# A change to a kernel

A Trainium2 kernel in raw Bass for eight cores. Each change is traced through the code before it is run; then its result is given, and at the end why.

## The inputs

From the reference program:

~~~python
D_MODEL = 2048
BATCH = 1
SEQ = 512
DEPTH = 1
DEC_BATCH = 1
DEC_SEQ = 64
PAST_LEN = 1024
CHUNK = 64
N_HEADS = D_MODEL // 256
HEAD_DIM = 128
D_ATTN = N_HEADS * HEAD_DIM
D_CONV = D_MODEL // 2
CONV_WIDTH = 31
Q_BLOCK = 128
EPS = 1e-6
D_IN = 4 * D_ATTN + N_HEADS + 3 * D_CONV + 2 * D_MODEL
kernel_name = "fox_conformer_gated_hybrid_stream_step"
_drawn_inputs = setup_inputs
def setup_inputs(seed: int = 0) -> dict:
    key = jax.random.key(seed)
    ks = jax.random.split(key, 24)
    n = jax.random.normal
    D = D_MODEL
    return {
        "x_prompt": n(ks[0], (BATCH, SEQ, D), jnp.float32),
        "x_sample": n(ks[1], (DEC_BATCH, DEC_SEQ, D), jnp.float32),
        "c_prompt": n(ks[2], (BATCH, D), jnp.float32),
        "c_sample": n(ks[3], (DEC_BATCH, D), jnp.float32),
        "cache_k": n(ks[4], (DEPTH, DEC_BATCH, PAST_LEN, N_HEADS, HEAD_DIM), jnp.float32),
        "cache_v": n(ks[5], (DEPTH, DEC_BATCH, PAST_LEN, N_HEADS, HEAD_DIM), jnp.float32),
        "cache_logf": jax.nn.log_sigmoid(3.0 + 0.5 * n(ks[6], (DEPTH, DEC_BATCH, PAST_LEN, N_HEADS), jnp.float32)),
        "state_conv": 0.5 * n(ks[7], (DEPTH, DEC_BATCH, CONV_WIDTH - 1, D_CONV), jnp.float32),
        "w_ada": 0.3 * D ** -0.5 * n(ks[8], (DEPTH, D, 3 * D), jnp.float32),
        "b_ada": 0.02 * n(ks[9], (DEPTH, 3 * D), jnp.float32),
        "norm_g": 1.0 + 0.05 * n(ks[10], (DEPTH, D), jnp.float32),
        "w_in": D ** -0.5 * n(ks[11], (DEPTH, D, D_IN), jnp.float32),
        "b_f": 3.0 + 0.5 * n(ks[12], (DEPTH, N_HEADS), jnp.float32),
        "q_norm_g": 1.0 + 0.05 * n(ks[13], (DEPTH, HEAD_DIM), jnp.float32),
        "k_norm_g": 1.0 + 0.05 * n(ks[14], (DEPTH, HEAD_DIM), jnp.float32),
        "conv_w": CONV_WIDTH ** -0.5 * n(ks[15], (DEPTH, CONV_WIDTH, D_CONV), jnp.float32),
        "conv_b": 0.02 * n(ks[16], (DEPTH, D_CONV), jnp.float32),
        "conv_ln_g": 1.0 + 0.05 * n(ks[17], (DEPTH, D_CONV), jnp.float32),
        "conv_ln_b": 0.02 * n(ks[18], (DEPTH, D_CONV), jnp.float32),
        "w_oa": D_ATTN ** -0.5 * n(ks[19], (DEPTH, D_ATTN, D), jnp.float32),
        "w_ob": D_CONV ** -0.5 * n(ks[20], (DEPTH, D_CONV, D), jnp.float32),
        "w_out": D ** -0.5 * n(ks[21], (DEPTH, D, D), jnp.float32),
    }
def setup_inputs(seed=0):
    import zlib
    import numpy as np
    out = dict(_drawn_inputs(seed))
    spreads = {}
    factors = {'cache_k': 8.0,
     'cache_v': 8.0,
     'cache_logf': 8.0,
     'state_conv': 3.671,
     'q_norm_g': 8.0,
     'conv_b': 8.0,
     'conv_ln_g': 27.187,
     'conv_ln_b': 64.0}
    for name, (base, spread) in spreads.items():
        noise = np.random.default_rng([zlib.crc32(name.encode()), seed]).standard_normal(out[name].shape)
        drawn = base * np.exp(spread * noise) if base else spread * noise
        out[name] = __import__('jax').numpy.asarray(drawn.astype(out[name].dtype))
    for name, factor in factors.items():
        out[name] = (out[name] * factor).astype(out[name].dtype)
    return out
~~~

## The kernel

This version passes the check below. Parts that the changes do not touch are left out, as marked.

~~~python
from contextlib import ExitStack
import concourse.bass as bass
from concourse import mybir
F32 = mybir.dt.float32
F32R = mybir.dt.float32r
ACT = mybir.ActivationFunctionType
ALU = mybir.AluOpType
AX = mybir.AxisListType
P = 128
D = 2048
KT = D // P
H = 8
DA = H * P
SEQ, NEW, PAST = 512, 64, 1024
# ... lines 15 to 17 left out
WIN = 512
# ... lines 19 to 23 left out
ST = WIN // P
CT = PAST // P
SHARED = WIN - NEW
PAST0 = PAST - SHARED
KEYS = WIN + PAST0
KEY_T = (KEYS + P - 1) // P
# ... lines 30 to 36 left out
UW = 1024
RING = 12
PARTS = 8
LANDED = RING - 4
LEAD_M = 4
LEAD_G = 4
LEAD = PARTS - 1
CW = 512
CK = UW // CW
HC = CW // P
PIECES = KT // CK
HEADS0 = 3
KV0 = 2 * HEADS0 + 1
KV0_W = KV0 * P
# ... lines 51 to 56 stand in the diff
F_ROWS = 48
B_KV, B_TURN, B_SC, B_SS = 2, 3, 4, 7
B_AV = B_SC + 2
B_K3 = KV0 - 1
B_F = 6
def make_plan():
    stream = []
# ... lines 64 to 72 stand in the diff
    def chunk(name, c):
        return [("chunk", name, c, q) for q in range(PIECES)]
    def mixed(kv, own, n):
        out = []
        for i, u in enumerate(own):
            out.append(u)
            if i * n // len(own) != (i + 1) * n // len(own):
                out.append(next(gates))
            if kv and i % (len(own) // 2) == len(own) // 2 - 1:
                out.append(kv.pop(0))
# ... lines 83 to 100 left out
    def at(engine, n, *stage):
        stages[engine].setdefault(n, []).append(stage)
    def pe(n, us, *stage):
        at("pe", n, *stage)
        busy[n] += us
    def ended(n):
        return sum(busy[:n + 1])
    def begins(us, n):
        m = n + 1
        while m < len(stream) - 1 and ended(m - 1) < ended(n) + us:
            m += 1
        return m
    def follows(us, n):
        m = n
# ... lines 115 to 121 stand in the diff
    at("act", n, "forget_exp")
    n = begins(4, n)
    at("dve", n, "forget_log")
    n = follows(6, n)
    pe(n, 2, "forget_sums")
    at("dve", n + 1, "bias")
# ... lines 128 to 131 left out
    bias = follows(4, n)
# ... lines 133 to 236 left out
    for j in range(KT // HC):
# ... lines 238 to 246 left out
        at("dve", where["out", j, PIECES - 1] + 1, "residual", j)
    return stream, stages
STREAM, PLAN = make_plan()
STEPS = len(STREAM) + 2
RAW_ONLY = ("ada", "gate")
SPLIT = {}
for _n, _u in enumerate(STREAM):
    if _u[0] not in RAW_ONLY:
# ... lines 255 to 260 stand in the diff
_n = FIRST
for _s in range(FIRST - 1, len(STREAM)):
    AHEAD[_s] = []
    while _n < len(STREAM) and (_s < FIRST and _n < FIRST + LEAD or _s >= FIRST and _n <= _s + LANDED
                                 and SPLIT.get(_n, 0) <= len([u for u in SPLIT if u <= _s]) - 1 + (LEAD if _s < FIRST_M else LEAD_M)):
        AHEAD[_s].append(_n)
        _n += 1
TWO_BANKS = len([u for u in STREAM[:WHERE["kv", H - 1, 1, KT // KV_K - 1]] if u[0] == "chunk" and u[3] == 0])
GATES = [u for u in STREAM if u[0] == "gate"]
CHUNKS = [u[1:3] for u in STREAM if u[0] == "chunk" and u[3] == 0]
TURNED = [s[1:] for n in range(STEPS) for s in PLAN["pe"].get(n, []) if s[0] == "turn"]
LAST_M = WHERE["chunk", "mb", KT // HC - 1, PIECES - 1]
def multiplied(n):
    return SPLIT[n] + 1
def chunk_done(name, c):
    return multiplied(WHERE["chunk", name, c, PIECES - 1])
def build(nc, a, o):
    ctx = ExitStack()
    with ctx:
        top = [((nc.sbuf_base + 63) // 64) * 64]
        def room(nbytes):
            at = top[0]
            top[0] += (nbytes + 31) // 32 * 32
            return at
        def place(name, shape, at, dt=F32):
            return nc.alloc_sbuf_tensor_at(name, shape, dt, offset=at)
        def sb(name, shape, dt=F32):
            n = 4
            for s in shape[1:]:
                n *= s
            return place(name, shape, room(n), dt)
# ... lines 292 to 298 stand in the diff
        x_t = place("x_t", [P, KT, WIN], x_at)
        h_lo = place("h_lo", [P, KT, WIN], x_at, F32R)
        top_was, top[0] = top[0], h_at
        x_own = sb("x_own", [OWN, D])
        b_gate = sb("b_gate", [OWN, D])
# ... lines 304 to 307 left out
        mg = sb("mg", [OWN, CW])
        mg_a = sb("mg_a", [OWN, CW])
# ... lines 310 to 313 left out
        ones = sb("ones", [P, P])
# ... lines 315 to 317 left out
        after = sb("after", [P, P])
# ... lines 319 to 321 left out
        c_silu = sb("c_silu", [P, KT])
# ... lines 323 to 334 left out
        shift_c = sb("shift_c", [P, KT])
        shift_s = sb("shift_s", [P, KT])
        scale_c = sb("scale_c", [P, KT])
# ... lines 338 to 363 left out
        ada_acc = place("ada_acc", [P, 2, 2, CW], gate_at)
# ... lines 365 to 367 left out
        rstd_x = place("rstd_x", [P, WIN], kv_at + 16 * WIN)
# ... lines 369 to 380 left out
        wf = place("wf", [P, KT, 32 + F_ROWS], pt_at + 4 * KT * H, F32R)
# ... lines 382 to 384 left out
        kn = place("kn", [P, WIN], kn_at)
        sq = place("sq", [P, WIN], kn_at + 4 * WIN)
        sq_lo = place("sq_lo", [P, WIN], kn_at + 4 * WIN, F32R)
        sq_hi = sb("sq_hi", [P, WIN], F32R)
        sq_c = place("sq_c", [P, H, OWN], kn_at)
        m_sig = place("m_sig", [OWN, 2, D], head_at)
        assert head_at + 4 * 2 * D <= kn_at
        ps = ctx.enter_context(nc.psum_tensor("ps", [P, 8, 512], F32))
        def sem(name):
            return ctx.enter_context(nc.semaphore(name))
        first_in, const_in, mask_landed, state_in = sem("first_in"), sem("const_in"), sem("mask_landed"), sem("state_in")
# ... lines 396 to 408 stand in the diff
        gp_done, gn_done, g_window, g_hi_ready, g_ready = sem("gp_done"), sem("gn_done"), sem("g_window"), sem("g_hi_ready"), sem("g_ready")
        chunk_read, turned, turn_read = sem("chunk_read"), sem("turned"), sem("turn_read")
        q_squared, q_summed, q_rooted, nat_ready = sem("q_squared"), sem("q_summed"), sem("q_rooted"), sem("nat_ready")
        qn_ready, sig_ready = sem("qn_ready"), sem("sig_ready")
        kinv_ready = sem("kinv_ready")
        sq_ready, sq_lo_ready, ss_done, root_ready, k_normed, kn_ready = (
            sem(n) for n in ("sq_ready", "sq_lo_ready", "ss_done", "root_ready", "k_normed", "kn_ready"))
        kv_kept, sel_ready, past_landed, pastv_landed = sem("kv_kept"), sem("sel_ready"), sem("past_landed"), sem("pastv_landed")
        sc_done, max_ready, exp_done = sem("sc_done"), sem("max_ready"), sem("exp_done")
        inv_ready, tr_done, pt_ready, av_done = sem("inv_ready"), sem("tr_done"), sem("pt_ready"), sem("av_done")
        attended, u_ready, conv_done, conv_tap = sem("attended"), sem("u_ready"), sem("conv_done"), sem("conv_tap")
        tail_ready = sem("tail_ready")
        m_ready, ya_turned, ya_hi_ready, ya_lo_ready = sem("m_ready"), sem("ya_turned"), sem("ya_hi_ready"), sem("ya_lo_ready")
        logf_stored, conv_stored, k_stored, v_stored, y_stored = (
            sem(n) for n in ("logf_stored", "conv_stored", "k_stored", "v_stored", "y_stored"))
        late_in, gate_summed, gate_ready = sem("late_in"), sem("gate_summed"), sem("gate_ready")
        sum_done, centred, sqc_ready = sem("sum_done"), sem("centred"), sem("sqc_ready")
        ln_rooted, ln_scaled, ln_silued, yb_ready = sem("ln_rooted"), sem("ln_scaled"), sem("ln_silued"), sem("yb_ready")
        yb_hi_ready, yb_lo_ready = sem("yb_hi_ready"), sem("yb_lo_ready")
        m_evac, mg_ready, mg_turned, mg_hi_ready, mg_lo_ready, y_mult, y_ready = (
            sem(n) for n in ("m_evac", "mg_ready", "mg_turned", "mg_hi_ready", "mg_lo_ready", "y_mult", "y_ready"))
# ... lines 430 to 438 stand in the diff
        def merge_gates(b, c):
            return m_sig[:, b, CW * c:CW * (c + 1)] if c else (z_sig, nat)[b][0:OWN]
        def turn_done(*use):
            return TURNED.index(use) + 1
        OWN_ROWS = OWN0 - (ST - 1) * P
        CONSTS = 16 * 9
        @block.sync
        def _(sp):
# ... lines 447 to 459 stand in the diff
                    sp.wait_ge(w_used, multiplied(n))
            def stage(what, t):
                if what == "past_k" and t < H:
                    if t:
# ... lines 464 to 483 left out
                if what == "store_k":
# ... lines 485 to 487 left out
                    sp.dma_start(o["k"][t], kn[:, OWN0:WIN]).then_inc(k_stored, 16)
            for g in range(4):
                sp.dma_start(x_t[:, 4 * g:4 * g + 4], a["x"][:, 4 * g:4 * g + 4]).then_inc(x_landed[g], 16)
            for n in range(2):
                load_piece(n)
            for dst, name in ((b_ada, "b_ada"), (norm_g, "norm_g"), (wf_in, "w_f"), (qk_g, "qk_g"), (b_f, "b_f"),
                              (valid_t, "valid_t"), (valid_u, "valid_u"), (fresh, "fresh"), (sel_col, "sel_col")):
# ... lines 495 to 502 stand in the diff
                    for dst, name in ((ln_gb, "ln_gb"), (conv_w, "conv_w"), (ext, "state")):
                        sp.dma_start(dst[:], a[name]).then_inc(state_in, 16)
                if n == LAST_M + RING + 1:
                    for rows in ROW_PARTS:
# ... lines 507 to 509 left out
                for s in PLAN["sp"].get(n - RING, []):
# ... lines 511 to 521 left out
        def _(pool):
# ... lines 523 to 528 left out
            pool.memset(wf[:].bitcast(F32), 0.0).then_inc(wf_zeroed, 1)
            pool.wait_ge(pool_step, 4)
            pool.affine_select(out=ident[:], in_=ident[:], compare_op=ALU.not_equal, fill=1.0, base=0,
                               pattern=[[-1, P]], channel_multiplier=1).then_inc(masks_ready, 1)
            pool.affine_select(out=upto[:], in_=ones[:], compare_op=ALU.is_ge, fill=0.0, base=0,
                               pattern=[[1, P]], channel_multiplier=-1).then_inc(masks_ready, 1)
            pool.affine_select(out=after[:], in_=ones[:], compare_op=ALU.is_gt, fill=0.0, base=0,
# ... lines 536 to 564 stand in the diff
                for w in range(W + 1):
                    if w < W:
                        if w >= 2:
                            pool.wait_ge(conv_done, W * c + w - 1)
                        elif c:
                            pool.wait_ge(conv_done, W * c)
                        pool.tensor_tensor(taps[:, w % 2], ext[:, four, w:w + OWN], conv_w[:, four, w:w + 1].broadcast_to([P, HC, OWN]),
                                           ALU.mult).then_inc(conv_tap, 1)
                    if w:
                        pool.wait_ge(conv_tap, W * c + w)
                        if w > 1:
                            pool.wait_ge(conv_done, W * c + w - 1)
                        pool.tensor_tensor(acc[:] if w < W else cv[:, four], taps[:, (w - 1) % 2],
                                           acc[:] if w > 1 else conv_w[:, four, W:W + 1].broadcast_to([P, HC, OWN]), ALU.add).then_inc(conv_done, 1)
# ... lines 579 to 589 stand in the diff
                if k % 4 == 0:
                    act.wait_ge(x_landed[k // 4], 16)
                if k >= 4:
                    act.wait_ge(sqx_used, max(1, k - 4))
                act.activation(sq_x[:, k % 4], x_t[:, k], ACT.Square).then_inc(sqx_ready, 1)
            act.wait_ge(masks_ready, 4)
            act.wait_ge(x_summed, 1)
            act.activation(rstd_x[:], ps[:, B_SS], ACT.Sqrt, scale=1.0 / D, bias=eps_c[:]).then_inc(rms_root, 1)
            act.wait_ge(const_in, CONSTS)
            act.wait_ge(wf_zeroed, 1)
            act.activation(wf[:, :, 32:32 + H], wf_in[:], ACT.Copy).then_inc(wf_hi_ready, 1)
            act.wait_ge(zeroed, 2)
            act.wait_ge(gp_done, 1)
# ... lines 603 to 618 stand in the diff
            act.wait_ge(w_used, multiplied(KV0_PIECES[-1]))
            act.wait_ge(xn_ready, KT)
            for h in range(HEADS0):
                act.activation(kv_raw[:, h, 0], ps[:, 2 * h], ACT.Copy).then_inc(k0_kept, 1)
            def stage(what, *arg):
                if what == "forget_exp":
# ... lines 625 to 627 left out
                    act.activation(e_f[:], e_f[:], ACT.Exp, scale=-1.0).then_inc(f_act, 1)
                    act.wait_ge(f_act, 2)
                    act.activation(e_f[:], e_f[:], ACT.Ln, bias=ones[:, 0:1]).then_inc(f_act, 1)
# ... lines 631 to 661 left out
                if what == "keep_kv":
                    h, v = arg
                    first = h == HEADS0 and v == 0
# ... lines 665 to 687 left out
                if what == "exp":
# ... lines 689 to 693 left out
                    act.activation(probs[0:OWN], ps[0:OWN, B_SC:B_SC + 3].rearrange("p b n -> p (b n)")[:, 0:KEYS], ACT.Exp,
                                   bias=stat_neg[0:OWN], accum_out=stat_sum[0:OWN]).then_inc(exp_done, 1)
# ... lines 696 to 720 left out
                if what == "merged_high":
                    j, = arg
                    act.wait_ge(mg_turned, j + 1)
                    act.activation(mg_hi[:, HC * j:HC * (j + 1)].rearrange("p j q -> p (j q)"), ps[:, B_SC + j % 2, 0:HC * OWN], ACT.Copy).then_inc(mg_hi_ready, 1)
            for n in range(FIRST, STEPS):
                for s in PLAN["act"].get(n, []):
                    stage(*s)
                for m in AHEAD.get(n, []):
                    if m in SPLIT:
                        hi(m)
        @block.vector
        def _(dve):
            steps = [0]
            def step(ins):
                ins.then_inc(dve_step, 1)
# ... lines 736 to 744 stand in the diff
                dve.wait_ge(*slot_landed(n))
# ... lines 746 to 768 stand in the diff
                if g == 0:
                    dve.tensor_copy(f_rows[:], sums).then_inc(f_rows_ready, 1)
                else:
                    dve.wait_ge(f_rows_ready, g)
                    dve.tensor_tensor(f_rows[:], f_rows[:], sums, ALU.add).then_inc(f_rows_ready, 1)
            def mods(g):
                dve.wait_ge(mod_cols, g + 1)
                two = slice(2 * g, 2 * g + 2)
                dve.tensor_tensor(shift_c[:, two], ps[:, B_SS, 0:2], b_ada[:, g, 0:2], ALU.add).then_inc(mod_read, 1)
                dve.wait_ge(mod_read, g + 1)
                step(dve.tensor_scalar(shift_s[:, two], shift_c[:, two], fresh[:], None, ALU.mult))
                step(dve.scalar_tensor_tensor(out=scale_c[:, two], in0=ps[:, B_SS, 2:4], scalar=1.0, in1=b_ada[:, g, 2:4], op0=ALU.add, op1=ALU.add))
                dve.tensor_tensor(scale_c[:, two], scale_c[:, two], norm_g[:, two], ALU.mult).then_inc(mod_ready, 1)
            for k in range(1, KT):
                dve.wait_ge(sqx_ready, k + 1)
                if k > 1:
# ... lines 785 to 823 stand in the diff
                    dve.wait_ge(zf_ready, 1)
                    dve.sem_inc(turn_read, 1)
                if what == "forget_log":
                    dve.wait_ge(f_act, 3)
                    dve.scalar_tensor_tensor(out=logf[:], in0=z_f[:], scalar=0.0, in1=e_f[:], op0=ALU.min, op1=ALU.subtract).then_inc(logf_ready, 1)
                    dve.wait_ge(logf_ready, 1)
                    dve.tensor_tensor(logf[:], logf[:], valid_t[:], ALU.mult).then_inc(logf_ready, 1)
                if what == "bias":
                    dve.wait_ge(gn_done, 1)
                    dve.wait_ge(g_ready, 2)
                    dve.scalar_tensor_tensor(out=g_full[:, 0:SHARED], in0=ps[0:H, B_SC, 0:SHARED], scalar=-1.0, in1=g_full[:, PAST0:PAST],
                                             op0=ALU.mult, op1=ALU.add).then_inc(g_window, 1)
# ... lines 836 to 902 left out
                if what == "k_inverse":
                    t, half = arg
# ... lines 905 to 1009 left out
            for n in range(FIRST, STEPS):
# ... lines 1011 to 1015 left out
                if STREAM[min(n + LEAD_G, len(STREAM) - 1)][0] == "gate":
                    gate(n + LEAD_G)
        @block.tensor
        def _(pe):
            pe.wait_ge(masks_ready, 4)
            pe.wait_ge(first_in, 32)
            for tt in range(CT):
                for t2 in range(tt, CT):
                    mm = pe.matmul(ps[0:H, tt // 4, P * (tt % 4):P * (tt % 4 + 1)], logf_past[:, t2], ones[:] if t2 > tt else after[:],
                                   start=(t2 == tt), stop=(t2 == CT - 1))
            mm.then_inc(gp_done, 1)
# ... lines 1027 to 1080 stand in the diff
                turns[0] += 1
                if what == "f":
                    pe.wait_ge(f_rows_ready, GROUPS)
                    pe.wait_ge(v0_kept, 2)
                    for st in range(ST):
                        half, first = st // 2, P * (st % 2)
                        for m in range(2):
                            row = 32 * half + H * m
                            mm = pe.matmul(ps[:, B_TURN, H * st:H * (st + 1)], f_rows[:, first:first + P], ident[0:F_ROWS, row:row + H], start=(m == 0), stop=(m == 1))
                elif what == "v":
# ... lines 1091 to 1094 left out
                    for st in range(ST):
                        mm = pe.transpose(ps[:, B_TURN, P * st:P * (st + 1)], kv_raw[:, i % HEADS0, 1, P * st:P * (st + 1)], ident[:])
                else:
                    rows = EXT if what == "u" else OWN
                    pe.wait_ge(nat_ready, NATS.index((what, i)) + 1)
                    for j in range(HC):
                        mm = pe.transpose(ps[:, B_TURN, rows * j:rows * (j + 1)], nat[0:rows, P * j:P * (j + 1)], ident[0:rows, 0:rows])
                mm.then_inc(turned, 1)
            def channel_sum(src, m):
                for c in range(H):
                    mm = pe.matmul(ps[:, B_SS, 0:OWN], ones[:], src[:, c], start=(c == 0), stop=(c == H - 1))
                mm.then_inc(sum_done, 1)
# ... lines 1107 to 1112 stand in the diff
                    for tt in range(ST):
                        for t2 in range(tt + 1):
                            mm = pe.matmul(ps[0:H, B_SC, P * tt:P * (tt + 1)], logf[:, t2], ones[:] if t2 < tt else upto[:], start=(t2 == 0), stop=(t2 == tt))
                    mm.then_inc(gn_done, 1)
                if what == "k_sum":
                    t, = arg
                    pe.wait_ge(sq_lo_ready, t + 1)
                    if t == 0:
                        pe.wait_ge(f_rows_ready, GROUPS)
# ... lines 1122 to 1125 left out
                if what == "scores":
# ... lines 1127 to 1143 left out
                    for b, at, n in banks:
                        mm = pe.matmul(ps[0:OWN, b, 0:n], qn[:, t], past_k[:, at - WIN:at - WIN + n] if at else kn[:], start=False, stop=True)
                    mm.then_inc(sc_done, 1)
                if what == "turn_probs":
                    t, = arg
                    pe.wait_ge(exp_done, t + 1)
                    for j in range(KEY_T):
                        n = min(P, KEYS - P * j)
                        mm = pe.transpose(ps[0:n, B_SC + j // 6, OWN * (j % 6):OWN * (j % 6 + 1)], probs[0:OWN, P * j:P * j + n], ident[0:OWN, 0:OWN])
                    mm.then_inc(tr_done, 1)
                if what == "values":
# ... lines 1155 to 1158 left out
                    for j in range(KEY_T):
                        n = min(P, KEYS - P * j)
                        mm = pe.matmul(ps[0:OWN, B_AV, 0:P], p_t[0:n, j], v_tok[:, j] if j < ST else past_v[0:n, j - ST], start=(j == 0), stop=(j == KEY_T - 1))
                    mm.then_inc(av_done, 1)
                if what == "turn_attended":
                    pe.wait_ge(attended, H)
                    for j in range(H):
                        mm = pe.transpose(ps[:, B_SC + j // HC, OWN * (j % HC):OWN * (j % HC + 1)], y_a[0:OWN, P * j:P * (j + 1)], ident[0:OWN, 0:OWN])
# ... lines 1167 to 1182 left out
                if what == "turn_merged":
# ... lines 1184 to 1189 left out
                    for i in range(HC):
                        mm = pe.transpose(ps[:, B_SC + j % 2, OWN * i:OWN * (i + 1)], mg[:, P * i:P * (i + 1)], ident[0:OWN, 0:OWN])
                    mm.then_inc(mg_turned, 1)
            def piece(n):
                kind, *arg = STREAM[n]
                pe.wait_ge(lo_ready, SPLIT[n] - len(KV0_PIECES) + 1)
                if kind == "kv":
# ... lines 1197 to 1201 left out
                    for kk in range(KV_K):
                        k = KV_K * r + kk
                        for m, (w, x) in enumerate(keys_first(n)):
                            mm = pe.matmul(ps[:, B_KV], w[:, P * kk:P * (kk + 1)], x[:, k], start=(k == 0 and m == 0), stop=(k == KT - 1 and m == 2))
                if kind == "chunk":
                    name, c, q = arg
                    first = EXT0 if name in ("gl", "gg") else OWN0
# ... lines 1209 to 1217 left out
                    for kk in range(CK):
                        k = CK * q + kk
                        for m, (x, w) in enumerate(frames_first(n, (h_hi, h_lo))):
                            mm = pe.matmul(ps[0:WIN - first, chunk_bank(name, c)], x[:, k, first:WIN], w[:, CW * kk:CW * (kk + 1)],
                                           start=(k == 0 and m == 0), stop=(k == KT - 1 and m == 2))
                if kind in ("pa", "pb"):
# ... lines 1224 to 1233 left out
                    for kk in range(CK):
                        k = CK * r + kk
                        for m, (x, w) in enumerate(frames_first(n, (yb_hi, yb_lo) if b else (ya_hi, ya_lo))):
                            mm = pe.matmul(ps[0:OWN, 2 * (j % 2) + b], x[:, k], w[:, CW * kk:CW * (kk + 1)],
                                           start=(k == 0 and m == 0), stop=(k == H - 1 and m == 2))
                if kind == "out":
# ... lines 1240 to 1246 left out
                    for kk in range(CK):
                        k = CK * q + kk
                        for m, (x, w) in enumerate(frames_first(n, (mg_hi, mg_lo))):
                            mm = pe.matmul(ps[0:OWN, B_F + j % 2], x[:, k], w[:, CW * kk:CW * (kk + 1)],
# ... lines 1251 to 1260 left out
def kernel(**inp):
# ... lines 1262 to 1266 left out
    of, at = {}, 0
# ... lines 1268 to 1276 left out
    def weights(piece):
# ... lines 1278 to 1282 left out
        if kind == "gate":
            k, half = arg
# ... lines 1285 to 1294 left out
    kv0 = np.concatenate([of["kv"[v]][:, P * h:P * (h + 1)] for h in range(HEADS0 + 1) for v in range(2)][:KV0], 1)
# ... lines 1296 to 1315 left out
    for core in range(CORES):
# ... lines 1317 to 1362 left out
~~~

## The check

Each version is built for the chip and then run in the instruction-level simulator with its race detector on. The run must end, and the outputs must be finite and agree with the reference within bounds. A version can fail by a data race, a semaphore race, a deadlock, NaN or inf, wrong values, a read of memory that it has not written, or a refusal by the build. The simulator fills memory that was never written with NaN and refuses most reads of bytes that still belong to an earlier tile.

## Change 1, to the kernel above

~~~diff
--- before.py
+++ after.py
@@ -51,6 +51,9 @@
 KV_K = UW // P
 PASS_US = 0.213
 GROUPS = KT // 2
+DIRECT = {0: (0, 2, 4, 6), 1: (0,)}
+SCALED = {g: (1, 5, 6) for g in range(2, GROUPS)}
+NORMED = ((0, 1, 2, 3, 4, 5), (6, 7), (8, 9), (10, 11), (12, 13), (14, 15), (), ())
 ROW_PARTS = (slice(0, 64), slice(64, OWN))
 F_AT = 256
 F_HALF = WIN // 2
@@ -64,9 +67,8 @@
     for g in range(GROUPS):
         for q in range(PIECES):
             stream.append(("ada", g, q))
-            ready = (1, 4) if g > 1 else (4, 6)
-            if g and q in ready:
-                stream.append(("kv0", g - 1, ready.index(q)))
+            if g and q in (0, 3):
+                stream.append(("kv0", g - 1, (0, 3).index(q)))
     stream += [("kv0", GROUPS - 1, i) for i in range(2)]
     first = len(stream)
     gates = iter([("gate", k, half) for k in range(KT) for half in range(D // UW)])
@@ -115,7 +117,10 @@
         while m < len(stream) - 1 and ended(m) < ended(n - 1) + us:
             m += 1
         return m
-    n = first + 1
+    n = first + 3
+    pe(n, 0.5, "forget_last")
+    at("dve", n + 1, "forget_added")
+    n += 2
     pe(n, 1, "turn", "f", 0)
     at("dve", n + 1, "forget_z")
     n = begins(0.5, n)
@@ -255,6 +260,21 @@
         SPLIT[_n] = len(SPLIT)
 WHERE = {u: n for n, u in enumerate(STREAM)}
 KV0_PIECES = [n for n, u in enumerate(STREAM) if u[0] == "kv0"]
+RAW = {}
+for _n, _u in enumerate(STREAM):
+    if _u[0] != "kv0":
+        RAW[_n] = len(RAW)
+RAW_PIECES = list(RAW)
+ADA_SCALED = [(g, q) for g in range(GROUPS) for q in SCALED.get(g, ())]
+ADA_DIRECT = [(g, q) for g in range(GROUPS) for q in DIRECT.get(g, ())]
+def ada_steps(g, q):
+    done = 0
+    for gg in range(g + 1):
+        for qq in range(PIECES if gg < g else q + 1):
+            if qq in DIRECT.get(gg, ()):
+                continue
+            done += 1 if qq in SCALED.get(gg, ()) else CK
+    return done
 FIRST = KV0_PIECES[-1] + 1
 FIRST_M = WHERE["chunk", "ma", 0, 0]
 AHEAD = {}
@@ -292,7 +312,9 @@
         w_at = room(4 * RING * UW)
         w_raw = place("w_raw", [P, RING, UW], w_at)
         w_lo = place("w_lo", [P, RING, UW], w_at, F32R)
-        w_hi = sb("w_hi", [P, PARTS, UW], F32R)
+        parts_at = room(4 * PARTS * UW)
+        w_hi = place("w_hi", [P, PARTS, UW], parts_at, F32R)
+        w_kv = place("w_kv", [P, PARTS, UW], parts_at)
         h_at = room(4 * KT * WIN)
         x_at = room(4 * KT * WIN)
         h_hi = place("h_hi", [P, KT, WIN], h_at, F32R)
@@ -396,13 +418,14 @@
         x_landed = [sem(f"x_landed{g}") for g in range(4)]
         w_landed = [sem(f"w_landed{r}") for r in range(RING)]
         hi_ready, lo_ready, w_used = sem("hi_ready"), sem("lo_ready"), sem("w_used")
-        kv0_lo_ready, gate_step = sem("kv0_lo_ready"), sem("gate_step")
+        kv0_landed = [sem(f"kv0_landed{i}") for i in range(PARTS)]
+        gate_step, ada_scaled, ada_direct = sem("gate_step"), sem("ada_scaled"), sem("ada_direct")
         masks_ready, pool_step, zeroed = sem("masks_ready"), sem("pool_step"), sem("zeroed")
         silu_c, sqx_ready, sqx_used = sem("silu_c"), sem("sqx_ready"), sem("sqx_used")
         x_summed = sem("x_summed")
         rms_root, rstdx_ready, xn_ready = sem("rms_root"), sem("rstdx_ready"), sem("xn_ready")
         ada_step, mod_cols, mod_read, mod_ready = sem("ada_step"), sem("mod_cols"), sem("mod_read"), sem("mod_ready")
-        h_ready, h_hi_ready, h_lo_ready, h_lo_last = sem("h_ready"), sem("h_hi_ready"), sem("h_lo_ready"), sem("h_lo_last")
+        h_ready, h_hi_ready, h_lo_ready = sem("h_ready"), sem("h_hi_ready"), sem("h_lo_ready")
         wf_zeroed, wf_hi_ready, wf_ready, f_done, qgs_ready = sem("wf_zeroed"), sem("wf_hi_ready"), sem("wf_ready"), sem("f_done"), sem("qgs_ready")
         k0_kept, v0_kept, f_rows_ready = sem("k0_kept"), sem("v0_kept"), sem("f_rows_ready")
         zf_ready, f_act, logf_ready = sem("zf_ready"), sem("f_act"), sem("logf_ready")
@@ -430,9 +453,9 @@
         dve_step = sem("dve_step")
         block = ctx.enter_context(nc.Block())
         def slot_landed(n):
-            return w_landed[n % RING], 16 * (n // RING + 1)
-        def width(n):
-            return KV0_W if STREAM[n][0] == "kv0" else UW
+            return w_landed[RAW[n] % RING], 16 * (RAW[n] // RING + 1)
+        def kv0_at(n):
+            return SPLIT[n] % PARTS
         def chunk_bank(name, c):
             i = CHUNKS.index((name, c))
             return i % 2 if i < TWO_BANKS else (i - TWO_BANKS) % 3
@@ -447,13 +470,22 @@
             sp.dma_start(c_in[:], a["c"]).then_inc(first_in, 16)
             sp.dma_start(logf_past[:], a["logf_past"]).then_inc(first_in, 16)
             def load_piece(n):
-                src = a["w_kv0"][KV0_PIECES.index(n)] if n in KV0_PIECES else a["w"][n - len([m for m in KV0_PIECES if m < n])]
-                sp.dma_start(w_raw[:, n % RING, 0:width(n)], src).then_inc(slot_landed(n)[0], 16)
+                if n in KV0_PIECES:
+                    if SPLIT[n] >= PARTS:
+                        sp.wait_ge(w_used, SPLIT[n] - PARTS + 1)
+                    sp.dma_start(w_kv[:, kv0_at(n), 0:KV0_W], a["w_kv0"][KV0_PIECES.index(n)]).then_inc(kv0_landed[kv0_at(n)], 16)
+                    return
+                if RAW[n] >= RING:
+                    wait_used(RAW_PIECES[RAW[n] - RING])
+                sp.dma_start(w_raw[:, RAW[n] % RING], a["w"][RAW[n]]).then_inc(slot_landed(n)[0], 16)
             def wait_used(n):
                 kind, *arg = STREAM[n]
                 if kind == "ada":
                     g, q = arg
-                    sp.wait_ge(ada_step, KT * g + CK * (q + 1))
+                    if (g, q) in ADA_DIRECT:
+                        sp.wait_ge(ada_direct, ADA_DIRECT.index((g, q)) + 1)
+                    else:
+                        sp.wait_ge(ada_step, ada_steps(g, q))
                 elif kind == "gate":
                     sp.wait_ge(gate_step, GATES.index(STREAM[n]) + 1)
                 else:
@@ -495,8 +527,6 @@
                 sp.dma_start(dst[:], a[name]).then_inc(const_in, 16)
             sp.dma_start(mask_in[64:65, :], a["mask"]).then_inc(mask_landed, 16)
             for n in range(2, len(STREAM)):
-                if n >= RING:
-                    wait_used(n - RING)
                 if n == FIRST + PARTS:
                     stage("past_k", 0)
                     stage("past_v", 0)
@@ -536,29 +566,6 @@
                                pattern=[[-1, P]], channel_multiplier=1).then_inc(masks_ready, 1)
             pool.affine_select(out=causal[:], in_=causal[:], compare_op=ALU.is_ge, fill=MASKED, base=0,
                                pattern=[[-1, P]], channel_multiplier=1).then_inc(masks_ready, 1)
-            def x_normed(k):
-                pool.tensor_tensor(x_t[:, k], x_t[:, k], rstd_x[:], ALU.mult).then_inc(xn_ready, 1)
-            pool.wait_ge(rstdx_ready, 1)
-            for k in range(4):
-                x_normed(k)
-            def weights_low(k):
-                n = WHERE["kv0", k // 2, k % 2]
-                pool.wait_ge(hi_ready, SPLIT[n] + 1)
-                pool.tensor_tensor(w_lo[:, n % RING, 0:KV0_W], w_raw[:, n % RING, 0:KV0_W], w_hi[:, SPLIT[n] % PARTS, 0:KV0_W].bitcast(F32),
-                                   ALU.subtract).then_inc(kv0_lo_ready, 1)
-            def hidden_low(k):
-                pool.wait_ge(h_hi_ready, k + 1)
-                pool.tensor_tensor(h_lo[:, k], x_t[:, k], h_hi[:, k].bitcast(F32), ALU.subtract).then_inc(h_lo_ready, 1)
-            for g in range(GROUPS):
-                weights_low(2 * g)
-                if g < GROUPS - 1:
-                    hidden_low(2 * g)
-                    hidden_low(2 * g + 1)
-                if 2 * g + 4 < KT:
-                    x_normed(2 * g + 4)
-                weights_low(2 * g + 1)
-                if 2 * g + 4 < KT:
-                    x_normed(2 * g + 5)
             for c in range(H // HC):
                 pool.wait_ge(u_ready, c + 1)
                 four = slice(HC * c, HC * (c + 1))
@@ -579,11 +586,10 @@
         @block.scalar
         def _(act):
             def hi(n):
-                s, w = SPLIT[n], width(n)
+                s = SPLIT[n]
                 act.wait_ge(*slot_landed(n))
-                if s >= PARTS:
-                    act.wait_ge(w_used, s - PARTS + 1)
-                act.activation(w_hi[:, s % PARTS, 0:w], w_raw[:, n % RING, 0:w], ACT.Copy).then_inc(hi_ready, 1)
+                act.wait_ge(w_used, s - PARTS + 1)
+                act.activation(w_hi[:, s % PARTS], w_raw[:, RAW[n] % RING], ACT.Copy).then_inc(hi_ready, 1)
             act.wait_ge(first_in, 32)
             act.activation(c_silu[:], c_in[:], ACT.Silu).then_inc(silu_c, 1)
             for k in range(KT):
@@ -603,16 +609,32 @@
             act.activation(g_rows[0:H, WIN:KEYS], ps[0:H, 0:2].rearrange("p b n -> p (b n)")[:, 0:PAST0], ACT.Copy).then_inc(g_hi_ready, 1)
             act.wait_ge(mask_landed, 16)
             act.activation(g_rows[64:65, :], mask_in[64:65, :], ACT.Copy).then_inc(g_ready, 1)
-            for g in range(GROUPS):
-                hi(WHERE["kv0", g, 0])
-                act.wait_ge(mod_ready, g + 1)
-                for k in (2 * g, 2 * g + 1):
-                    act.wait_ge(xn_ready, k + 1)
-                    for slots, shift in ((slice(0, SHARED), shift_s), (slice(SHARED, WIN), shift_c)):
-                        act.activation(x_t[:, k, slots], x_t[:, k, slots], ACT.Identity, scale=scale_c[:, k:k + 1], bias=shift[:, k:k + 1]).then_inc(h_ready, 1)
-                    act.wait_ge(h_ready, 2 * k + 2)
-                    act.activation(h_hi[:, k], x_t[:, k], ACT.Copy).then_inc(h_hi_ready, 1)
-                hi(WHERE["kv0", g, 1])
+            def scaled(g, q):
+                if (g, q) not in ADA_SCALED:
+                    return
+                n = WHERE["ada", g, q]
+                act.wait_ge(*slot_landed(n))
+                for kk in range(CK):
+                    k = CK * q + kk
+                    w = w_raw[:, RAW[n] % RING, CW * kk:CW * (kk + 1)]
+                    act.activation(w, w, ACT.Copy, scale=c_silu[:, k:k + 1]).then_inc(ada_scaled, 1)
+            def hidden(k):
+                act.wait_ge(mod_ready, k // 2 + 1)
+                act.wait_ge(xn_ready, k + 1)
+                for slots, shift in ((slice(0, SHARED), shift_s), (slice(SHARED, WIN), shift_c)):
+                    act.activation(x_t[:, k, slots], x_t[:, k, slots], ACT.Identity, scale=scale_c[:, k:k + 1], bias=shift[:, k:k + 1]).then_inc(h_ready, 1)
+            def hidden_high(k):
+                act.wait_ge(h_ready, 2 * k + 2)
+                act.activation(h_hi[:, k], x_t[:, k], ACT.Copy).then_inc(h_hi_ready, 1)
+            for g in range(1, GROUPS + 1):
+                scaled(g, 1)
+                hidden(2 * g - 2)
+                hidden(2 * g - 1)
+                hidden_high(2 * g - 2)
+                scaled(g, 4)
+                hidden_high(2 * g - 1)
+                scaled(g, 5)
+                scaled(g, 6)
             for n in AHEAD[FIRST - 1]:
                 if n in SPLIT:
                     hi(n)
@@ -736,9 +758,9 @@
                 steps[0] += 1
                 dve.wait_ge(dve_step, steps[0])
             def lo(n):
-                s, w = SPLIT[n], width(n)
-                dve.wait_ge(hi_ready, s + 1)
-                dve.tensor_tensor(w_lo[:, n % RING, 0:w], w_raw[:, n % RING, 0:w], w_hi[:, s % PARTS, 0:w].bitcast(F32), ALU.subtract).then_inc(lo_ready, 1)
+                s = SPLIT[n]
+                dve.wait_ge(hi_ready, s - KT + 1)
+                dve.tensor_tensor(w_lo[:, RAW[n] % RING], w_raw[:, RAW[n] % RING], w_hi[:, s % PARTS].bitcast(F32), ALU.subtract).then_inc(lo_ready, 1)
             def gate(n):
                 i = GATES.index(STREAM[n])
                 _, k, half = STREAM[n]
@@ -746,23 +768,44 @@
                 dst = gate_acc[:, UW * half:UW * (half + 1)]
                 if k == 0:
                     dve.wait_ge(mod_cols, GROUPS)
-                    ins = dve.tensor_scalar(dst, w_raw[:, n % RING], c_silu[:, k:k + 1], None, ALU.mult)
+                    ins = dve.tensor_scalar(dst, w_raw[:, RAW[n] % RING], c_silu[:, k:k + 1], None, ALU.mult)
                 else:
                     dve.wait_ge(gate_step, i + 1 - D // UW)
-                    ins = dve.scalar_tensor_tensor(out=dst, in0=w_raw[:, n % RING], scalar=c_silu[:, k:k + 1], in1=dst, op0=ALU.mult, op1=ALU.add)
+                    ins = dve.scalar_tensor_tensor(out=dst, in0=w_raw[:, RAW[n] % RING], scalar=c_silu[:, k:k + 1], in1=dst, op0=ALU.mult, op1=ALU.add)
                 ins.then_inc(gate_step, 1)
+            added = {g: [] for g in range(GROUPS)}
             def ada(g, q):
-                n = WHERE["ada", g, q]
+                if (g, q) in ADA_DIRECT:
+                    return
+                n, first = WHERE["ada", g, q], not added[g]
+                before, acc_g = ada_steps(g, q - 1), ada_acc[:, g % 2]
+                added[g].append(q)
+                if (g, q) in ADA_SCALED:
+                    dve.wait_ge(ada_scaled, CK * (ADA_SCALED.index((g, q)) + 1))
+                    dve.wait_ge(ada_step, before)
+                    dst = acc_g.rearrange("p i c -> p (i c)")
+                    dve.tensor_tensor(dst, dst, w_raw[:, RAW[n] % RING], ALU.add).then_inc(ada_step, 1)
+                    return
                 dve.wait_ge(*slot_landed(n))
                 for kk in range(CK):
                     k = CK * q + kk
-                    dst, w = ada_acc[:, g % 2, k % 2], w_raw[:, n % RING, CW * kk:CW * (kk + 1)]
-                    if k < 2:
+                    dst, w = acc_g[:, kk], w_raw[:, RAW[n] % RING, CW * kk:CW * (kk + 1)]
+                    if first:
+                        if g >= 2 and kk == 0:
+                            dve.wait_ge(mod_cols, g - 1)
                         ins = dve.tensor_scalar(dst, w, c_silu[:, k:k + 1], None, ALU.mult)
                     else:
-                        dve.wait_ge(ada_step, KT * g + k - 1)
+                        after_scaled = (g, q - 1) in ADA_SCALED
+                        dve.wait_ge(ada_step, before if after_scaled else before - 1 + kk)
                         ins = dve.scalar_tensor_tensor(out=dst, in0=w, scalar=c_silu[:, k:k + 1], in1=dst, op0=ALU.mult, op1=ALU.add)
                     ins.then_inc(ada_step, 1)
+            def x_normed(k):
+                dve.wait_ge(rstdx_ready, 1)
+                dve.tensor_tensor(x_t[:, k], x_t[:, k], rstd_x[:], ALU.mult).then_inc(xn_ready, 1)
+            def hidden_low(k):
+                dve.wait_ge(h_hi_ready, k + 1)
+                dve.wait_ge(w_used, multiplied(KV0_PIECES[k]))
+                dve.tensor_tensor(h_lo[:, k], x_t[:, k], h_hi[:, k].bitcast(F32), ALU.subtract).then_inc(h_lo_ready, 1)
             def f_added(g):
                 dve.wait_ge(f_done, g + 1)
                 sums = ps[0:F_ROWS, B_SS, F_AT:F_AT + F_HALF]
@@ -785,39 +828,55 @@
                     dve.wait_ge(sqx_used, k - 1)
                 dve.tensor_tensor(rstd_x[:], rstd_x[:] if k > 1 else sq_x[:, 0], sq_x[:, k % 4], ALU.add).then_inc(sqx_used, 1)
             dve.wait_ge(silu_c, 1)
-            for g in range(GROUPS):
+            for q in range(4):
+                ada(0, q)
+            dve.wait_ge(rms_root, 1)
+            dve.reciprocal(rstd_x[:], rstd_x[:]).then_inc(rstdx_ready, 1)
+            for k in NORMED[0][:2]:
+                x_normed(k)
+            for q in range(4, PIECES):
+                ada(0, q)
+            for k in NORMED[0][2:]:
+                x_normed(k)
+            for g in range(1, GROUPS):
                 for q in range(PIECES):
                     ada(g, q)
-                    if g == 0 and q == 4:
-                        dve.wait_ge(rms_root, 1)
-                        dve.reciprocal(rstd_x[:], rstd_x[:]).then_inc(rstdx_ready, 1)
-                    if g == 0 and q == 6:
+                    if g == 1 and q == 1:
+                        mods(0)
+                    if g == 1 and q == 2:
                         dve.wait_ge(const_in, CONSTS)
                         dve.tensor_scalar(q_gs[:], qk_g[:, 0:1], SCALE, None, ALU.mult).then_inc(qgs_ready, 1)
                         dve.wait_ge(wf_hi_ready, 1)
                         dve.tensor_tensor(wf[:, :, 32 + H:32 + 2 * H], wf_in[:], wf[:, :, 32:32 + H].bitcast(F32), ALU.subtract).then_inc(wf_ready, 1)
-                    if g == 1 and q == 0:
                         dve.wait_ge(g_hi_ready, 1)
                         step(dve.tensor_copy(g_full[:].rearrange("p (b n) -> p b n", b=2), ps[0:H, 0:2]))
                         dve.tensor_tensor(g_rows[32:32 + H, WIN:KEYS], g_full[:, 0:PAST0], g_rows[0:H, WIN:KEYS].bitcast(F32), ALU.subtract).then_inc(g_ready, 1)
-                    if g and q == 1:
+                    if g > 1 and q == 2:
                         mods(g - 1)
-                    if g >= 2 and q == 6:
-                        f_added(g - 2)
+                    if q == 3:
+                        for k in NORMED[g]:
+                            x_normed(k)
+                    if g > 1 and q in (5, 6):
+                        hidden_low(2 * g - 9 + q)
+                    if g > 2 and q == 6:
+                        f_added(g - 3)
             mods(GROUPS - 1)
-            for k in (KT - 2, KT - 1):
-                dve.wait_ge(h_hi_ready, k + 1)
-                dve.tensor_tensor(h_lo[:, k], x_t[:, k], h_hi[:, k].bitcast(F32), ALU.subtract).then_inc(h_lo_last, 1)
-            f_added(GROUPS - 2)
+            hidden_low(KT - 4)
+            hidden_low(KT - 3)
+            f_added(GROUPS - 3)
             for n in AHEAD[FIRST - 1]:
                 if n in SPLIT:
                     lo(n)
-            f_added(GROUPS - 1)
+            hidden_low(KT - 2)
+            hidden_low(KT - 1)
+            f_added(GROUPS - 2)
             dve.wait_ge(w_used, multiplied(KV0_PIECES[-1]))
             dve.wait_ge(xn_ready, KT)
             for h in range(HEADS0):
                 dve.tensor_copy(kv_raw[:, h, 1], ps[:, 2 * h + 1]).then_inc(v0_kept, 1)
             def stage(what, *arg):
+                if what == "forget_added":
+                    f_added(GROUPS - 1)
                 if what == "forget_z":
                     dve.wait_ge(turned, turn_done("f", 0))
                     dve.tensor_tensor(z_f[:], ps[:, B_TURN, 0:ST * H].rearrange("p (s h) -> p s h", h=H), b_f[:], ALU.add).then_inc(zf_ready, 1)
@@ -1027,54 +1086,70 @@
             pe.wait_ge(sqx_used, KT - 1)
             pe.matmul(ps[:, B_SS], ones[:], rstd_x[:], start=True, stop=True).then_inc(x_summed, 1)
             def keys_first(n):
-                hi, lo = w_hi[:, SPLIT[n] % PARTS], w_lo[:, n % RING]
+                hi, lo = w_hi[:, SPLIT[n] % PARTS], w_lo[:, RAW[n] % RING]
                 return ((hi, h_hi), (hi, h_lo), (lo, h_hi))
             def frames_first(n, parts):
-                hi, lo = w_hi[:, SPLIT[n] % PARTS], w_lo[:, n % RING]
+                hi, lo = w_hi[:, SPLIT[n] % PARTS], w_lo[:, RAW[n] % RING]
                 return ((parts[0], hi), (parts[1], hi), (parts[0], lo))
+            def mod_direct(g, q):
+                n = WHERE["ada", g, q]
+                pe.wait_ge(*slot_landed(n))
+                if (g, q) == ADA_DIRECT[0]:
+                    pe.wait_ge(silu_c, 1)
+                    pe.wait_ge(rms_root, 1)
+                elif q == DIRECT[g][0]:
+                    pe.wait_ge(mod_ready, g)
+                for m in range(4):
+                    for kk in range(CK):
+                        k = CK * q + kk
+                        mm = pe.matmul(ps[:, B_SS, m:m + 1], w_raw[:, RAW[n] % RING, CW * kk + P * m:CW * kk + P * (m + 1)], c_silu[:, k:k + 1],
+                                       start=(q == DIRECT[g][0] and m == 0 and kk == 0), stop=False)
+                mm.then_inc(ada_direct, 1)
             def mod_sums(g):
-                pe.wait_ge(ada_step, KT * (g + 1))
-                if g:
-                    pe.wait_ge(mod_ready, g)
-                else:
-                    pe.wait_ge(rms_root, 1)
-                if g >= 2:
-                    pe.wait_ge(f_rows_ready, g - 1)
+                pe.wait_ge(ada_step, ada_steps(g, PIECES - 1))
+                pe.wait_ge(mod_ready, g) if g else pe.wait_ge(rms_root, 1)
+                if g >= 3:
+                    pe.wait_ge(f_rows_ready, g - 2)
                 for m in range(4):
                     for i in range(2):
-                        mm = pe.matmul(ps[:, B_SS, m:m + 1], ada_acc[:, g % 2, i, P * m:P * (m + 1)], ones[:, 0:1], start=(i == 0), stop=(i == 1))
+                        mm = pe.matmul(ps[:, B_SS, m:m + 1], ada_acc[:, g % 2, i, P * m:P * (m + 1)], ones[:, 0:1], start=(g not in DIRECT and m == 0 and i == 0), stop=(m == 3 and i == 1))
                 mm.then_inc(mod_cols, 1)
+            def forget_logits(g):
+                if g == 0:
+                    pe.wait_ge(wf_ready, 1)
+                else:
+                    pe.wait_ge(f_rows_ready, g)
+                pe.wait_ge(mod_ready, min(g + 3, GROUPS))
+                pe.wait_ge(h_lo_ready, 2 * g + 2)
+                for kf in (2 * g, 2 * g + 1):
+                    for m, x in enumerate((h_hi, h_lo)):
+                        for half in range(2):
+                            at = 32 * (1 - half)
+                            mm = pe.matmul(ps[0:F_ROWS, B_SS, F_AT:F_AT + F_HALF], wf[:, kf, at:at + F_ROWS], x[:, kf, F_HALF * half:F_HALF * (half + 1)],
+                                           start=(kf == 2 * g and m == 0 and half == 0), stop=(kf == 2 * g + 1 and m == 1 and half == 1))
+                mm.then_inc(f_done, 1)
+            for q in DIRECT[0]:
+                mod_direct(0, q)
             mod_sums(0)
             for k in range(KT):
                 g, i = k // 2, k % 2
-                n = WHERE["kv0", g, i]
-                pe.wait_ge(kv0_lo_ready, k + 1)
+                n = KV0_PIECES[k]
                 if k == 0:
+                    for q in DIRECT[1]:
+                        mod_direct(1, q)
                     pe.wait_ge(g_ready, 2)
-                if g < GROUPS - 1:
-                    pe.wait_ge(h_lo_ready, k + 1)
-                else:
-                    pe.wait_ge(h_lo_last, i + 1)
+                pe.wait_ge(kv0_landed[kv0_at(n)], 16 * (SPLIT[n] // PARTS + 1))
+                pe.wait_ge(h_ready, 2 * k + 2)
                 for j in range(KV0):
-                    if i and j == (KV0 // 2 if g else 0) and g < GROUPS - 1:
+                    if i and j == 1 and g < GROUPS - 1:
                         mod_sums(g + 1)
-                    for m, (w, x) in enumerate(keys_first(n)):
-                        mm = pe.matmul(ps[:, j], w[:, P * j:P * (j + 1)], x[:, k], start=(k == 0 and m == 0), stop=(k == KT - 1 and m == 2))
+                    mm = pe.matmul(ps[:, j], w_kv[:, kv0_at(n), P * j:P * (j + 1)], x_t[:, k], start=(k == 0), stop=(k == KT - 1))
                 mm.then_inc(w_used, 1)
-                if i:
-                    if k == 1:
-                        pe.wait_ge(wf_ready, 1)
-                    if g < GROUPS - 1:
-                        pe.wait_ge(mod_ready, g + 2)
-                    else:
-                        pe.wait_ge(f_rows_ready, g)
-                    for kf in (k - 1, k):
-                        for m, x in enumerate((h_hi, h_lo)):
-                            for half in range(2):
-                                at = 32 * (1 - half)
-                                mm = pe.matmul(ps[0:F_ROWS, B_SS, F_AT:F_AT + F_HALF], wf[:, kf, at:at + F_ROWS], x[:, kf, F_HALF * half:F_HALF * (half + 1)],
-                                               start=(kf < k and m == 0 and half == 0), stop=(kf == k and m == 1 and half == 1))
-                    mm.then_inc(f_done, 1)
+                if i and g:
+                    forget_logits(g - 1)
+            def keys_first(n):
+                hi, lo = w_hi[:, SPLIT[n] % PARTS], w_lo[:, RAW[n] % RING]
+                return ((hi, h_hi), (hi, h_lo), (lo, h_hi))
             turns = [0]
             def turn(what, i):
                 pe.wait_ge(turn_read, turns[0])
@@ -1107,6 +1182,8 @@
             def stage(what, *arg):
                 if what == "turn":
                     turn(*arg)
+                if what == "forget_last":
+                    forget_logits(GROUPS - 1)
                 if what == "forget_sums":
                     pe.wait_ge(logf_ready, 2)
                     pe.wait_ge(k0_kept, HEADS0)
~~~

### Trace

1. Hunks in diff order.
 - Plan: `DIRECT`, `SCALED`, `NORMED`; `kv0` pieces follow ada pieces 0 and 3; `forget_last` on PE at first+3, `forget_added` on DVE one step later, the `f` turn later still.
 - Indices: `RAW` numbers the non-kv0 pieces; `ada_steps`; `w_raw` slots become RAW mod 12.
 - Memory: `w_kv` (F32) aliases `w_hi`.
 - Semaphores: `kv0_landed` (8), `ada_scaled` and `ada_direct` arrive; `kv0_lo_ready` and `h_lo_last` go.
 - SP: ring waits move into `load_piece`.
 - Pool: normalising, `weights_low` and `hidden_low` leave.
 - ACT: `scaled`, `hidden`, `hidden_high`.
 - DVE: new `ada`, `x_normed`, `hidden_low`, reordered group loop; the `const_in` wait moves.
 - PE: `mod_direct`, `mod_sums`, `forget_logits`, kv0 in plain F32 from `w_kv` and `x_t`.

2. Ring. Ada pieces have RAW 0..63. RAW 12 is (1,4), reusing (0,0)'s slot: `wait_used` takes `ada_direct >= 1`. RAW 20, (2,4), waits for (1,0): `ada_direct >= 5`, and PE issues (0,0),(0,2),(0,4),(0,6),(1,0) in that order. At FIRST, RAW 64 uses slot 4 and waits on RAW 52, (6,4), through `ada_steps`. Slots close.

3. `w_kv`. Pieces 0..7 fill slots 0..7; piece 8 waits `w_used >= 1`, piece 15 `w_used >= 8`. The first `hi` has s=16 and waits `w_used >= 9`, so piece 8 in slot 0 has been read. `lo` asks `hi_ready >= s-16+1 = 1`, since kv0 no longer increments it. Closed.

4. Ada counts. CK=2. Group 0 adds pieces 1,3,5,7: 8 steps. Group 1 adds seven: 22 in total. Group 2 adds 2+1+2+2+2+1+1+2 = 13. For (2,1), `before` = 24, so the whole accumulator is written before the 1024-wide add. For (2,2), `after_scaled` gives 25. For (2,3), `before - 1 + kk` gives 26, 27. For (2,0), `mod_cols >= 1` protects accumulator 0 from the PE read of group 0. Closed.

5. Bank 7. `mod_direct(0,0)` starts once at m=0, kk=0, clearing the bank's bits after `rms_root`, the ACT read. By the Trainium skill on PSUM, columns 1..3 then overwrite at their first write and add afterwards. `mod_sums(0)` has no start and adds. Group 1 starts at (1,0) after `mod_ready >= 1`; no `forget_logits` falls between it and `mod_sums(1)`, because that needs g nonzero. Groups 2 on start at m=0, i=0. Before `mod_sums(3)`, `f_rows_ready >= 1` covers the one forget sum issued. Before `forget_logits(0)`, `mod_ready >= 3` covers the columns of group 2. Closed.

6. Does `hidden_low`, now on DVE, overwrite x before kv0 reads it? `h_lo` shares x_t's bytes. It waits `w_used >= k+1` and `h_hi_ready >= k+1`; PE read x_t after `h_ready >= 2k+2`. For k=0 this is w_used 1; for k=15, 16. Closed.

7. Cycles. DVE at g=2, q=5 waits w_used 1, needing `mod_ready` 1 and ACT's hidden(0), both earlier. ACT issues scaled(2,1) before waiting `mod_ready >= 2`, which DVE gives at (2,2). At g=3, q=6, `f_added(0)` needs `forget_logits(0)`, after k=3, with mod_ready 3 from (3,2) and h_lo_ready 2. At the end the `lo` calls need w_used up to 15; k=14 follows `forget_logits(5)`, which needs f_rows_ready 5 from g=7, q=6. No cycle.

8. Do the main pieces reach h_lo 14 and 15 too early? PE holds h_lo_ready 14 from `forget_logits(6)`, and 16 at first+3. The printed part of `mixed` adds a kv piece only after half of `own`; its calls and the waits at lines 1197 to 1201 are left out, so this is not the deciding place.

9. Waits lost with moved blocks. The old DVE loop had `dve.wait_ge(const_in, CONSTS)` at g=0, q=6, before `mods(0)` at g=1, q=1. The new loop prints `if g == 1 and q == 1: mods(0)` and only then `if g == 1 and q == 2:` with that wait. The question is whether `mods(0)` still knows that its constants have landed.

10. `mods(0)` reads `b_ada[:, 0, 0:2]`, `fresh[:]`, `b_ada[:, 0, 2:4]` and `norm_g[:, 0:2]`. SP loads all three among nine DMAs that increment `const_in`, to 144 = CONSTS. Inside `mods` the only outside wait is `mod_cols >= 1`; the others are on DVE's own `mod_read` and `dve_step`.

11. Could `mod_cols` carry it? `mod_sums(0)` waits `ada_step >= 8` and `rms_root >= 1`. `mod_direct(0,q)` waits slot landings, `silu_c` and `rms_root`. ACT increments `rms_root` before its own `act.wait_ge(const_in, CONSTS)`, so that later wait is not behind it. PE's earlier waits are `masks_ready`, `first_in` and `sqx_used`; none comes after `const_in`.

12. Could DVE's own waits carry it? Before (1,1) it waits on `sqx_ready`, `sqx_used`, `silu_c`, `rms_root`, `rstdx_ready`, `ada_step` and slot landings of ada pieces. Those pieces from index 2 are issued by SP after the constants, but the Trainium skill on DMA says completion is not FIFO per issuing engine and only a DMA's own full count shows that its data landed. SP waits for `const_in` nowhere in the printed code, and none of its ring waits comes before piece (1,1). The later `const_in` wait at q=2 is behind the reads. Nothing orders the DMA writes of `b_ada`, `fresh` and `norm_g` before the DVE reads.

13. Remaining places. ACT's `hidden` comes after ACT's own `const_in` wait. `q_gs` and `wf` still follow DVE's wait. The new F32 matmuls read SBUF and write single banks of at most 512 columns. The in-place ACT scaling names SBUF and a [P,1] scale. No other fault shows.

14. Forecast: the wait order in steps 9 to 12 is fixed in the program and holds on every schedule. The data would probably have landed by then, so values may look right, but the race detector should report unordered accesses between the constant loads and `mods(0)`, before any later concern matters.

Verdict before the run: it fails with a data race (chance of passing: 10 in 100).

### Result

The version passed the check. It also gave the right result on a Trainium2 chip.

## Why change 1 passed

A near version failed with a data race:

~~~text
PsumBankConflict: PSUM bank conflict (core 0): DVE READ(ps) and the earlier PE WRITE(ps) both use PSUM bank 7, partitions 0-31, and nothing orders them: the earlier instruction is PE instruction #135 and engine DVE is only synchronized with PE instructions through #123.
Prior Instruction I-3960 :  PE Matmult out=[dt.float32@ps_set+3840:[[4096, 48], [1, 256]]] in=[dt.float32r@h_hi_53_set+768:[[8192, 128], [1, 256]], dt.float32r@wf_129_set+80:[[1280, 128], [1, 48]]] start_tensor_calc=False stop_tensor_calc=False tile_size=(128, 64) tile_position=(0, 0) 
[cut]
~~~

From that version to this one:

~~~diff
--- before.py
+++ after.py
@@ -854,11 +854,11 @@
                     if g > 1 and q == 2:
                         mods(g - 1)
-                    if g > 1 and q == 4:
-                        hidden_low(2 * g - 4)
-                        hidden_low(2 * g - 3)
-                    if g > 2 and q == 5:
+                    if q == 3:
+                        for k in NORMED[g]:
+                            x_normed(k)
+                    if g > 1 and q in (5, 6):
+                        hidden_low(2 * g - 9 + q)
+                    if g > 2 and q == 6:
                         f_added(g - 3)
-                for k in NORMED[g]:
-                    x_normed(k)
             mods(GROUPS - 1)
             hidden_low(KT - 4)
@@ -1120,4 +1120,5 @@
                 else:
                     pe.wait_ge(f_rows_ready, g)
+                pe.wait_ge(mod_ready, min(g + 3, GROUPS))
                 pe.wait_ge(h_lo_ready, 2 * g + 2)
                 for kf in (2 * g, 2 * g + 1):
~~~

The place most easily broken is PSUM bank 7: `mods` reads columns 0 to 3, and `forget_logits` writes 256 columns from `F_AT`. By the Trainium skill on PSUM, different columns of one bank still collide.

The loop issues `mod_sums(2)` during k=3 and `forget_logits(0)` right after it. DVE runs `mods(2)` only at g=3, q=2, while `h_lo_ready >= 2` comes from group 2. So that wait alone leaves the `mods(2)` reads unordered with the forget matmuls.

The near version's message fits. Output offset 3840 is bank 7, column 256. Its operand offsets 768 and 80 decode to kf=1, half=1, m=0 of `forget_logits(0)`. The message does not name the DVE read, but its numbers do. Counting PE's matmuls in the printed order, #123 is the last of `mod_sums(2)`, the one whose `mod_cols` increment `mods(2)` waits for. #135 is the sixth of `forget_logits(0)`, so the read is in `mods(2)`.

`pe.wait_ge(mod_ready, min(g + 3, GROUPS))` orders them: `mod_ready` reaches 3 only after both reads of `mods(2)`. For g=5 it asks for 8. The hunk that moves `x_normed`, `hidden_low` and `f_added` does not order this pair.

The early `mods(0)` read of the constants has no `const_in` wait before it, and the checker reported nothing. Likely it credits DVE with earlier DMAs on SP's queue once a later one is waited for. The skill page on DMA says completion is not FIFO per issuing engine, and its case is a later transfer on one engine. It also says that an engine's increment lands only after every earlier write from that engine, so the full count of a later transfer on all 16 engines covers the earlier ones. The chip run was right; not run is any slower landing.

The trace in hindsight. Step 5 named the protecting wait and closed the bank correctly. The wrong turn is steps 12 and 14: "Nothing orders the DMA writes of `b_ada`, `fresh` and `norm_g` before the DVE reads", turned into a certain report on every schedule.

The facts in steps 9 to 11 recount correctly: nine DMAs, 144, and no `const_in` wait before `mods(0)`. What went unchecked is how the detector treats two DMAs from one queue. SP issues the constants before `for n in range(2, len(STREAM))`, and DVE waits on `slot_landed` for later pieces such as (0,3) and (1,1). Step 12 noticed this and dismissed it with "only a DMA's own full count shows that its data landed". That is not shown for the checker, and it is wider than the skill page's rule, under which a later transfer on all 16 engines also shows it.

The passing version still has that unwaited read. By the skill page a later piece's full count guards it on the chip if that piece runs on all 16 engines, as a 128-partition transfer does; the layout of `a["w"]` is not printed. The one chip run gave the right result.

To carry over. When matmul groups that share a PSUM bank are reordered, check that each later writer waits for the reader of the earlier group, even at other columns. When a DMA wait moves behind a read, judge the chip by the completion rule, but do not assume that the checker reports a pair on one DMA queue.
